# A change to a kernel

A Trainium2 kernel in raw Bass. Each change is traced through the code before it is run; then its result is given, and at the end why.

## The inputs

From the reference program:

~~~python
D_MODEL = 1024
BATCH = 1
SEQ = 512
DEPTH = 1
HEAD_DIM = 64
A_Q_HEADS = 6
A_KV_HEADS = 2
A_GROUPS = A_Q_HEADS // A_KV_HEADS
B_Q_HEADS = 6
B_KV_HEADS = 2
B_GROUPS = B_Q_HEADS // B_KV_HEADS
M_HEADS = 4
N_MEM = 256
GRID_W = 64
Q_BLOCK = 128
WINDOW = 128
ROPE_THETA = 10000.0
N_BRANCHES = 3
N_EXPERTS = 32
TOP_K = 4
D_EXPERT = D_MODEL
SWIGLU_ALPHA = 1.702
SWIGLU_LIMIT = 7.0
MOE_BLOCK = 128
EPS = 1e-6
A_Q = A_Q_HEADS * HEAD_DIM
A_KV = A_KV_HEADS * HEAD_DIM
B_Q = B_Q_HEADS * HEAD_DIM
B_KV = B_KV_HEADS * HEAD_DIM
M_Q = M_HEADS * HEAD_DIM
GATE_W = N_BRANCHES * D_MODEL
IN_WIDTH = A_Q + 2 * A_KV + B_Q + 2 * B_KV + M_Q + GATE_W
kernel_name = "hybrid_gated_gqa_window_memory_moe_encoder"
_drawn_inputs = setup_inputs
def setup_inputs(seed: int = 0) -> dict:
    key = jax.random.key(seed)
    ks = jax.random.split(key, 24)
    f32 = jnp.float32
    w = lambda k, shape, fan_in: jax.random.normal(k, shape, f32) * fan_in ** -0.5
    gain = lambda k, shape: 1.0 + 0.02 * jax.random.normal(k, shape, f32)
    small = lambda k, shape, sc: sc * jax.random.normal(k, shape, f32)
    L = DEPTH
    return {
        "x": jax.random.normal(ks[0], (BATCH, SEQ, D_MODEL), f32),
        "mem": jax.random.normal(ks[1], (BATCH, N_MEM, D_MODEL), f32),
        "norm_mix": gain(ks[2], (L, D_MODEL)),
        "w_in": w(ks[3], (L, D_MODEL, IN_WIDTH), D_MODEL),
        "q_norm_a": gain(ks[4], (L, HEAD_DIM)),
        "k_norm_a": gain(ks[5], (L, HEAD_DIM)),
        "sink_b": small(ks[6], (L, B_Q_HEADS), 0.5),
        "norm_mem": gain(ks[7], (L, D_MODEL)),
        "w_mem_kv": w(ks[8], (L, D_MODEL, 2 * M_Q), D_MODEL),
        "w_branch_a": w(ks[9], (L, A_Q, D_MODEL), A_Q),
        "w_branch_b": w(ks[10], (L, B_Q, D_MODEL), B_Q),
        "w_branch_m": w(ks[11], (L, M_Q, D_MODEL), M_Q),
        "w_out": w(ks[12], (L, D_MODEL, D_MODEL), D_MODEL),
        "norm_ffn": gain(ks[13], (L, D_MODEL)),
        "w_router": w(ks[14], (L, D_MODEL, N_EXPERTS), D_MODEL),
        "b_router": small(ks[15], (L, N_EXPERTS), 0.01),
        "w_gate_up": w(ks[16], (L, N_EXPERTS, D_MODEL, 2 * D_EXPERT), D_MODEL),
        "b_gate_up": small(ks[17], (L, N_EXPERTS, 2 * D_EXPERT), 0.02),
        "w_down": w(ks[18], (L, N_EXPERTS, D_EXPERT, D_MODEL), D_EXPERT),
        "b_down": small(ks[19], (L, N_EXPERTS, D_MODEL), 0.02),
        "norm_final": gain(ks[20], (D_MODEL,)),
    }
def setup_inputs(seed=0):
    import zlib
    import numpy as np
    out = dict(_drawn_inputs(seed))
    spreads = {}
    factors = {'norm_mix': 3.018,
     'q_norm_a': 6.422,
     'k_norm_a': 7.023,
     'sink_b': 61.576,
     'norm_mem': 5.471,
     'b_gate_up': 18.361,
     'b_down': 21.312,
     'norm_final': 8.678,
     'norm_ffn': 4.428,
     'b_router': 6.634}
    for name, (base, spread) in spreads.items():
        noise = np.random.default_rng([zlib.crc32(name.encode()), seed]).standard_normal(out[name].shape)
        drawn = base * np.exp(spread * noise) if base else spread * noise
        out[name] = __import__('jax').numpy.asarray(drawn.astype(out[name].dtype))
    for name, factor in factors.items():
        out[name] = (out[name] * factor).astype(out[name].dtype)
    return out
~~~

## The kernel

This version passes the check below. Parts that the changes do not touch are left out, as marked.

~~~python
from contextlib import ExitStack
import numpy as np
import concourse.bass as bass
from concourse import mybir
ALU = mybir.AluOpType
ACT = mybir.ActivationFunctionType
AX_X = mybir.AxisListType.X
F32 = mybir.dt.float32
F32R = mybir.dt.float32r
BF16 = mybir.dt.bfloat16
I32 = mybir.dt.int32
U32 = mybir.dt.uint32
P = 128
D = 1024
SEQ = 512
TB = SEQ // P
KD = D // P
# ... lines 18 to 25 left out
SCALE = HD ** -0.5
MASKED = -1e30
N_EXP = 32
TOP_K = 4
ALPHA = 1.702
LIMIT = 7.0
SLOTS = 96
QUARTER = 32
TRIOS = SLOTS // QUARTER
QCOLS = D // 4
# ... lines 36 to 44 left out
COLS = 512
# ... lines 46 to 67 left out
    before = (p[:, None] < p[None, :]).astype(np.float32)
# ... lines 69 to 71 left out
    engine, depth = p // 8, 2 * (p % 4) + p % 8 // 4
# ... lines 73 to 77 left out
    def __init__(self, eng, sem, start=0):
        self.eng, self.sem, self.n = eng, sem, start
# ... lines 80 to 85 left out
def encoder_kernel(nc, x, mem, norm_mix, w_in, q_norm_a, k_norm_a, sink_b, norm_mem, w_mem_kv,
# ... lines 87 to 89 left out
    with ctx:
        KIB = 1024
        base = -(-nc.sbuf_base // 32) * 32
        ctx.enter_context(nc.sbuf_tensor("whole_sbuf", [P, (nc.sbuf_usable_end - base - 64) // 4], F32))
        def sb(name, shape, dt, at):
            return nc.alloc_sbuf_tensor_at(name, shape, dt, offset=base + at)
        def sem(name):
            return ctx.enter_context(nc.semaphore(name))
# ... lines 98 to 157 left out
        bias_all = sb("bias_all", [P, N_EXP, 2, 8], F32, 202 * KIB)
        bias_sb = sb("bias_sb", [P, 2, QCOLS], F32, 204 * KIB)
# ... lines 160 to 169 left out
        before = small("before", [P, P], F32)
# ... lines 171 to 212 left out
        xt = sb("xt", [P, TRIOS, KD, QUARTER], F32, 160 * KIB)
        slot_table = sb("slot_table", [P, 2, NJ], F32, 164 * KIB)
        sum_rows = sb("sum_rows", [P, NJ, TRIOS], I32, 164 * KIB + 448)
        slot_gates = sb("slot_gates", [P, NJ, TRIOS], F32, 164 * KIB + 1120)
        xg = [sb(f"xg{i}", [P, D], F32, (166 + 4 * i) * KIB) for i in range(2)]
        xq = [sb(f"xq{i}", [P, TRIOS, QCOLS], F32, (166 + 4 * i) * KIB) for i in range(2)]
        act_t = sb("act_t", [P, KD * SLOTS], F32, 174 * KIB)
# ... lines 220 to 226 stand in the diff
        at = 192 * KIB
        job_table = small("job_table", [1, 2, 64], I32)
        mark_sb = small("mark_sb", [1, 1], F32)
        mark_act = small("mark_act", [1, 1], F32)
        sg_mark = small("sg_mark", [1, 1], F32)
        bias_now = small("bias_now", [P, 1, 16], F32)
# ... lines 233 to 235 left out
        limits = small("limits", [P, 3], F32)
# ... lines 237 to 249 left out
        y_hi_last = sb("y_hi_last", [P, TRIOS, QCOLS], F32R, 170 * KIB)
        y_lo_last = sb("y_lo_last", [P, TRIOS, QCOLS], F32R, 184 * KIB)
# ... lines 252 to 254 left out
        ps = ctx.enter_context(nc.psum_tensor("ps", [P, 8, 512], F32))
# ... lines 256 to 266 left out
        raw_in = [sem(f"raw_in{i}") for i in range(2)]
        first_in = sem("first_in")
        gu_in = [sem(f"gu_in{i}") for i in range(8)]
        dn_in = [sem(f"dn_in{i}") for i in range(2)]
# ... lines 271 to 278 stand in the diff
        pool_chain = sem("pool_chain")
        dve_chain = sem("dve_chain")
        sq_done = sem("sq_done")
# ... lines 282 to 319 left out
        h2_done = sem("h2_done")
# ... lines 321 to 340 left out
        hot_ready = sem("hot_ready")
# ... lines 342 to 346 left out
        table_ready = sem("table_ready")
# ... lines 348 to 366 left out
        under_limit = sem("under_limit")
        sg_ready = sem("sg_ready")
        l_ready = sem("l_ready")
        gs_ready = sem("gs_ready")
# ... lines 371 to 419 left out
        def split_high(act, u, parts=(0, 1)):
            if u >= 2:
                act.wait_ge(gemm_ps, GEMMS[u - 1])
            for n in parts:
                a, b = halves(u)[n]
                act.wait_ge(*((first_in, 16) if u == a == 0 else (raw_in[u % 2], RAW_BASE[u])))
                nc.scalar.activation(wh[u % 2][:, a * COLS:b * COLS], raw[u % 2][:, a * COLS:b * COLS],
                                     ACT.Copy).then_inc(wh_done, 1)
        def split_low(dve, u, parts=(0, 1)):
            for n in parts:
                a, b = halves(u)[n]
                dve.wait_ge(wh_done, 2 * u + n + 1)
                nc.vector.tensor_tensor(wl[u % 2][:, a * COLS:b * COLS], raw[u % 2][:, a * COLS:b * COLS],
                                        wh[u % 2][:, a * COLS:b * COLS].bitcast(F32), ALU.subtract).then_inc(wl_done, 1)
# ... lines 434 to 456 left out
        def stream(b, p):
            return KD + b * PARTS + p
        def wait_part(eng, i, m):
            eng.wait_ge(gemm_ps, i * (2 * PARTS) + (G1 + m + 1))
        block = ctx.enter_context(nc.Block())
        @block.sync
        def _(sp):
# ... lines 464 to 470 left out
            sp.dma_start(kview(raw[0], KD, COLS)[:, 0:mid, :], w_in_k[:, 0:mid, 0:COLS]).then_inc(first_in, 16)
            for t in range(TB):
                sp.dma_start(x_sb[:, t, 0:COLS], x[0, t * P:(t + 1) * P, 0:COLS]).then_inc(x_left_in[t], 16)
            for t in range(TB):
                sp.dma_start(x_sb[:, t, COLS:], x[0, t * P:(t + 1) * P, COLS:]).then_inc(x_right_in[t], 16)
            sp.dma_start(kview(raw[0], KD, COLS)[:, mid:, :], w_in_k[:, mid:, 0:COLS]).then_inc(raw_in[0], 16)
# ... lines 477 to 480 left out
            for h in range(8):
                gain = q_norm_a if h < N_Q else k_norm_a
                sp.dma_start(head_gain[:, h, :], gain.to_broadcast([P, HD])).then_inc(rope_in, 16)
            sp.dma_start(sinks[:], sink_b.to_broadcast([P, N_Q])).then_inc(rope_in, 16)
# ... lines 485 to 490 left out
            sp.dma_start(ffn_gain[:], norm_ffn.to_broadcast([P, D])).then_inc(router_in, 16)
            sp.wait_ge(gemm_ps, GEMMS[16])
            sp.dma_start(router_w[:], w_router[0].rearrange("(k p) e -> p k e", p=P)).then_inc(router_in, 16)
            sp.dma_start(router_b[:], b_router.to_broadcast([P, N_EXP])).then_inc(router_in, 16)
# ... lines 495 to 512 left out
            for t in range(TB):
                sp.wait_ge(x2_done, TB + t + 1)
                sp.dma_start(x_rows[t * P:(t + 1) * P, :], x2[:, t, :]).then_inc(rows_out, 16)
                sp.wait_ge(h2_done, t + 1)
# ... lines 517 to 519 left out
            sp.wait_ge(table_ready, 1)
# ... lines 521 to 528 left out
            with sp.Fori(0, pairs_but_one) as i:
                for b in range(2):
# ... lines 531 to 535 left out
                    for m in range(DN_PAIRS):
                        wait_part(sp, i, stream(b, KD + 2 * m + 1))
                        load_dn(e_dn, m)
            e_last = sp.value_load(job_table[0:1, 0, bass.ds(pairs_but_one * 2 + 1, 1)], min_val=0, max_val=N_EXP - 1)
            wait_part(sp, pairs_but_one, stream(0, KD - 1))
            for t in range(TB):
                sp.dma_start(down_bias[N_EXP * t:N_EXP * (t + 1), :], b_down[0]).then_inc(down_bias_in, 16)
            for m in range(DN_PAIRS):
                wait_part(sp, pairs_but_one, stream(0, KD + 2 * m + 1))
                load_dn(e_last, m)
            sp.wait_ge(act_ready, pairs_but_one * 2 + 2)
            sp.dma_start(final_gain[:], norm_final.rearrange("(a n) -> a n", a=1).to_broadcast([P, D])).then_inc(fgain_in, 16)
# ... lines 548 to 553 left out
            for n in range(2):
                sp.wait_ge(out_ready, TB + n)
                sp.dma_start(out[0, SEQ - P:SEQ, n * COLS:(n + 1) * COLS], xf[:, TB - 1, n * COLS:(n + 1) * COLS]).then_inc(out_done, 16)
            sp.wait_ge(out_done, 16 * (TB + 1))
        @block.scalar
        def _(act):
# ... lines 560 to 564 left out
            for n in range(2):
                split_high(act, 0, (n,))
                for k in range(n * KD // 2, (n + 1) * KD // 2):
                    act.wait_ge(tr_ps, k + 1)
                    nc.scalar.activation(h_hi[:, k, :], ps[:, k, :], ACT.Identity, scale=gains[:, k:k + 1]).then_inc(h_hi_done, 1)
# ... lines 570 to 581 left out
            def take_mem():
                for q in range(KD // 2):
                    act.wait_ge(tr_ps, KD + q + 1)
                    for k in (2 * q, 2 * q + 1):
                        ins = nc.scalar.activation(mem_hi[:, k, :], ps[:, 4 + q, (k % 2) * N_MEM:(k % 2 + 1) * N_MEM], ACT.Identity,
                                                   scale=gains[:, KD + k:KD + k + 1])
# ... lines 588 to 608 left out
            def take_item(n):
# ... lines 610 to 612 left out
                nc.scalar.activation(k_t[:] if kind == "k" else q_t[:, slot, :], ps[:, bank, :], ACT.Copy).then_inc(qk_done, 1)
            def exps(s):
# ... lines 615 to 619 left out
                for g in range(2):
                    nc.scalar.activation(probs[:, 2 * (s % 2) + g, 0:w], ps[:, 2 * (s % 2) + g, 0:w], ACT.Exp, bias=neg_max[:, s % 2, g:g + 1],
                                         scale=SCALE, accum_out=row_sum[:, s % 2, g:g + 1]).then_inc(exp_done, 1)
# ... lines 623 to 625 left out
            def take_probs_t(s):
# ... lines 627 to 630 left out
                for g in range(2):
                    act.wait_ge(pt_ps, 2 * s + g + 1)
                    nc.scalar.activation(probs_t[:, s % 2, g, lo:hi, :], ps[:, 4 + g, 0:(hi - lo) * P].rearrange("p (c q) -> p c q", q=P),
                                         ACT.Copy).then_inc(pt_done, 1)
            def take_y(n):
                act.wait_ge(y_ps, TB * (n + 1))
                nc.scalar.activation(y_t[:, TWO_HEADS[n][2], :], ps[:, 6 + n % 2, :], ACT.Copy).then_inc(y_done, 1)
            for h in range(2):
                act.dma_start(bias_all[:, :, h, :], b_gate_up[0].rearrange("e (h p c) -> h p e c", h=2, c=8)[h]).then_inc(bias_all_in, 16)
# ... lines 640 to 642 left out
            for s in range(STEPS):
                if s + 1 < STEPS:
                    exps(s + 1)
                if s == 0:
                    act.wait_ge(gemm_ps, GEMMS[4])
                    take_proj(3, lambda t: [(kv_mem[:, t, :], 0, COLS)], row=TB)
# ... lines 649 to 657 left out
            nc.scalar.activation(y_hi[:], y_t[:], ACT.Copy).then_inc(y_hi_done, 1)
            def take_merged(ks):
                for k in ks:
                    act.wait_ge(mt_ps, k + 1)
                    nc.scalar.activation(h_hi[:, k, :], ps[:, k, :], ACT.Copy).then_inc(m_hi_done, 1)
            for i in range(6):
                g = 4 + 2 * i
                for t in range(TB):
                    act.wait_ge(gemm_ps, GEMMS[g] + t + 1)
                    if i:
                        act.wait_ge(gated_done, TB * (i - 1) + t + 1)
                    nc.scalar.activation(gate_sb[:, t, :], ps[:, t, :], ACT.Sigmoid, scale=row_rstd[:, t:t + 1]).then_inc(gate_done, 1)
                if i == 5:
                    take_merged(range(KD // 2))
# ... lines 672 to 677 stand in the diff
                    act.wait_ge(sq2_done, t)
                dump = 2
                if t == TB - 1:
                    act.wait_ge(top_ready, TB - 1)
# ... lines 682 to 687 left out
            def take_x2(t):
# ... lines 689 to 691 left out
                nc.scalar.activation(x2_t[:, 4:8, :], ps[:, 1, :].rearrange("p (k m) -> p k m", k=4),
                                     ACT.Copy).then_inc(x2t_a, 1)
            for t in range(TB):
                square(t)
                if t < TB - 1:
                    take_x2(t)
                root(t)
            for t in range(TB):
# ... lines 700 to 728 stand in the diff
                for b in range(2):
# ... lines 730 to 745 stand in the diff
            nc.scalar.activation(mark_act[:], ones[0:1, 0:1], ACT.Sqrt).then_inc(last_gate_kept, 1)
            act.wait_ge(last_gate_kept, 1)
            act.wait_ge(gate_kept, pairs_but_one * 2 + 2)
            wait_part(act, pairs_but_one, stream(0, PARTS + DN_PARTS - 1))
            for g in range(TRIOS):
                nc.scalar.activation(y_hi_last[:, g, :], ps[:, 4 + g, 0:QCOLS], ACT.Copy,
                                     scale=y_gate[:, 1, g:g + 1]).then_inc(y_hi_ready, 1)
            for t in range(TB):
# ... lines 754 to 756 left out
                else:
                    act.wait_ge(last_ps, TB)
                    rows = ps[:, 4:8, 0:QCOLS]
# ... lines 760 to 762 left out
                nc.scalar.activation(f_rt[:, t:t + 1], f_ss[:, t:t + 1], ACT.Sqrt, bias=limits[:, 2:3], scale=1.0 / D).then_inc(frt_ready, 1)
        @block.gpsimd
        def _(pool):
# ... lines 766 to 773 left out
            def keep_gather_row(s, j):
                nc.gpsimd.tensor_tensor(gather_row[:, s:s + 1, :], sum_rows[:, bass.ds(j, 1), :], no_rows[:].rearrange("p (a g) -> p a g", a=1),
                                        ALU.add).then_inc(rows_kept, 1)
            def keep_sum_row(s, j):
                nc.gpsimd.tensor_tensor(sum_row[:, s:s + 1, :], sum_rows[:, bass.ds(j, 1), :], no_rows[:].rearrange("p (a g) -> p a g", a=1),
                                        ALU.add).then_inc(rows_kept, 1)
            def gather(s, rows):
                nc.gpsimd.indirect_dma_start(out=xg[s][:], out_offset=None, in_=h2_rows,
                                             in_offset=bass.IndirectOffsetOnAxis(ap=rows, axis=0),
                                             bounds_check=SEQ - 1, oob_is_err=False).then_inc(xg_in[s], 16)
            def gather_quarters(s):
                for g in range(TRIOS):
                    nc.gpsimd.indirect_dma_start(out=xq[s][:, g, :], out_offset=None, in_=h2_rows.rearrange("r (q n) -> (r q) n", q=4),
                                                 in_offset=bass.IndirectOffsetOnAxis(ap=gather_row[:, s, g:g + 1], axis=0),
                                                 bounds_check=4 * SEQ - 1, oob_is_err=False).then_inc(xg_in[s], 16)
            def add_rows(s):
                for g in range(TRIOS):
                    nc.gpsimd.indirect_dma_start(out=x_rows.rearrange("r (q n) -> (r q) n", q=4),
                                                 out_offset=bass.IndirectOffsetOnAxis(ap=sum_row[:, s, g:g + 1], axis=0),
                                                 in_=y_sb[:, g, :], in_offset=None, bounds_check=4 * SEQ - 1, oob_is_err=False,
                                                 compute_op=ALU.add).then_inc(added, 16)
            pool.dma_start(x_rows[SEQ:SEQ + SLOTS, :], x[0, 0:SLOTS, :]).then_inc(added, 16)
            pool.wait_ge(h2_done, TB)
            nc.gpsimd.memset(limits[:, 0:1], LIMIT)
            nc.gpsimd.memset(limits[:, 1:2], LIMIT_SIG)
            nc.gpsimd.memset(limits[:, 2:3], EPS).then_inc(limits_ready, 1)
# ... lines 800 to 845 left out
        def _(dve):
# ... lines 847 to 858 left out
            nc.vector.tensor_scalar(row_ms[:, 0:6], row_ss[:, 0:6], 1.0 / D, EPS, ALU.mult, ALU.add).then_inc(ms_ready, 1)
# ... lines 860 to 873 left out
            nc.vector.tensor_scalar(head_ss[:], head_ss[:], 1.0 / HD, EPS, ALU.mult, ALU.add).then_inc(ms_ready, 1)
# ... lines 875 to 907 left out
            def maxima(s):
# ... lines 909 to 915 left out
                if kind == "b":
                    dve.wait_ge(max_ready, s + 1)
                    nc.vector.tensor_tensor(sink_arg[:, s % 2, :], neg_max[:, s % 2, :], of_pair(sinks, j), ALU.add).then_inc(arg_ready, 1)
# ... lines 919 to 948 left out
            for i in range(6):
# ... lines 950 to 955 left out
                for t in range(TB):
# ... lines 957 to 967 left out
                    nc.vector.tensor_tensor(m, m, gated[:, t % 2, :], ALU.add).then_inc(merge_done, 1)
# ... lines 969 to 972 left out
            def add_x(n, t):
                dve.wait_ge(gemm_ps, GEMMS[16 + n] + t + 1)
                v = x2[:, t, n * COLS:(n + 1) * COLS]
                nc.vector.tensor_tensor(v, v, ps[:, 4 * n + t, :], ALU.add).then_inc(x2_done, 1)
            def norm_h2(t):
                dve.wait_ge(sq2_done, t + 1)
                nc.vector.tensor_scalar(row_ms[:, t:t + 1], row_ss[:, t:t + 1], 1.0 / D, EPS, ALU.mult, ALU.add).then_inc(ms2_ready, 1)
                dve.wait_ge(rt2_ready, t + 1)
                step.link(nc.vector.reciprocal(row_rstd[:, t:t + 1], row_rt[:, t:t + 1]))
                nc.vector.scalar_tensor_tensor(out=h2[:, t, :], in0=x2[:, t, :], scalar=row_rstd[:, t:t + 1], in1=ffn_gain[:],
                                               op0=ALU.mult, op1=ALU.mult).then_inc(h2_done, 1)
# ... lines 984 to 992 left out
            def take_top(t):
                dve.wait_ge(lg_ps, t + 1)
                bank = LOGITS_BANK[t]
                step.link(nc.vector.scalar_tensor_tensor(out=logits[:, t, :], in0=ps[:, bank, 0:N_EXP], scalar=row_rstd[:, t:t + 1], in1=router_b[:],
                                                         op0=ALU.mult, op1=ALU.add))
# ... lines 998 to 1001 left out
                else:
                    step.link(ins)
                    step.inc(nc.vector.tensor_tensor(taken_0[:, t + 1:t + 2], taken_0[:, t:t + 1], chosen_0[:, t:t + 1], ALU.add))
                step.inc(nc.vector.max_index(top_i[:, t, :], top_v[:, t, :], logits[:, t, :]))
                nc.vector.tensor_scalar(top_neg[:, t:t + 1], top_v[:, t, 0:1], -1.0, None, ALU.mult).then_inc(top_ready, 1)
            experts = counter[:, 0:N_EXP].rearrange("p (e k) -> p e k", k=1).to_broadcast([P, N_EXP, TOP_K])
# ... lines 1008 to 1010 left out
            def choose(t):
                step.link(nc.vector.tensor_tensor(one_hot[:, t, :, :], experts,
                                                  top_if[:, t:t + 1, 0:TOP_K].to_broadcast([P, N_EXP, TOP_K]), ALU.is_equal))
                step.link(nc.vector.tensor_reduce(chosen[:, t, :], one_hot[:, t, :, :], AX_X, ALU.add))
                ins = nc.vector.tensor_tensor(chosen_sum[:, t + 1, :], chosen_sum[:, t, :], chosen[:, t, :], ALU.add)
# ... lines 1016 to 1021 left out
            dve.wait_ge(const_in, 32)
            nc.vector.tensor_tensor(router_g[:], router_w[:], gains[:, 2 * KD:3 * KD].rearrange("p (k a) -> p k a", a=1).to_broadcast([P, KD, N_EXP]),
                                    ALU.mult).then_inc(router_g_ready, 1)
            step.inc(nc.vector.memset(chosen_sum[:, 0, :], 0.0))
# ... lines 1026 to 1031 stand in the diff
            for t in range(TB):
                add_x(1, t)
                take_x2(t)
                norm_h2(t)
# ... lines 1036 to 1042 left out
            step.link(nc.vector.scalar_tensor_tensor(out=rank_0[:], in0=ps[:, 7, 0:TB], scalar=1.0, in1=chosen_0[:], op0=ALU.add, op1=ALU.mult))
            nc.vector.tensor_tensor(slot_hot_0[:], slot_of[:, 1:2, :].to_broadcast([P, TB, P]),
                                    rank_0[:].rearrange("p (t a) -> p t a", a=1).to_broadcast([P, TB, P]), ALU.is_equal).then_inc(hot_0_ready, 1)
# ... lines 1046 to 1048 left out
            nc.vector.scalar_tensor_tensor(out=gather_row_0[:, 0:1], in0=row_miss_0[:], scalar=-1.0, in1=ps[:, 2, 0:1],
                                           op0=ALU.add, op1=ALU.add).then_inc(row_0_ready, 1)
# ... lines 1051 to 1054 left out
            step.link(nc.vector.tensor_reduce(blocks[:], count_gt[:].rearrange("p m e -> p e m"), AX_X, ALU.add))
            step.link(nc.vector.tensor_scalar(blocks[:, 0:1], blocks[:, 0:1], 1.0, None, ALU.max))
            step.link(nc.vector.tensor_tensor_scan(blocks_end[:], ones[:, 0:N_EXP], blocks[:], 0.0, ALU.mult, ALU.add))
            nc.vector.tensor_tensor(blocks_start[:], blocks_end[:], blocks[:], ALU.subtract).then_inc(blocks_ready, 1)
            step.inc(nc.vector.tensor_scalar(job_table[0:1, 1, 1:2], blocks_end[0:1, N_EXP - 1:N_EXP], 0.5, -0.75, ALU.mult, ALU.add))
# ... lines 1060 to 1065 stand in the diff
            nc.vector.tensor_tensor(job_hot[:], job_ge[:], job_lt[:], ALU.mult).then_inc(hot_ready, 1)
            for t in range(TB):
                step.inc(nc.vector.tensor_tensor(place_hot[:, t, :, :], one_hot[:, t, :, :],
                                                 place[:, t, :].rearrange("p (e k) -> p e k", k=1).to_broadcast([P, N_EXP, TOP_K]), ALU.mult))
            dve.wait_ge(hot_ps, 1)
            step.link(nc.vector.tensor_copy(job_table[0:1, 0, 0:NJ], ps[0:1, 3, 0:NJ]))
            nc.vector.memset(table_end[:], 0.0).then_inc(table_ready, 1)
            for t in range(TB):
                step.inc(nc.vector.tensor_reduce(dest[:, t * TOP_K:(t + 1) * TOP_K], place_hot[:, t, :, :].rearrange("p e k -> p k e"), AX_X, ALU.add))
            dve.wait_ge(dve_chain, step.n)
            step.link(nc.vector.tensor_scalar(dest_job[:], dest[:], 1.0 / SLOTS, 0.5 / SLOTS - 0.5, ALU.mult, ALU.add))
            step.link(nc.vector.tensor_copy(dest_jobf[:], dest_job[:]))
            step.inc(nc.vector.scalar_tensor_tensor(out=dest_slot[:], in0=dest_jobf[:], scalar=-float(SLOTS), in1=dest[:],
                                                    op0=ALU.mult, op1=ALU.add))
            dve.wait_ge(top_exp, TB)
            step.link(nc.vector.reciprocal(top_inv[:], top_sum[:]))
            step.inc(nc.vector.tensor_tensor(dest_vals[:, :, 1].rearrange("p (t k) -> p t k", t=TB), top_e[:],
                                             top_inv[:].rearrange("p (t a) -> p t a", a=1).to_broadcast([P, TB, TOP_K]), ALU.mult))
            def number_hots():
                dve.wait_ge(dve_chain, step.n)
                dve.wait_ge(rows_out, 16 * (1 + 2 * TB))
                nc.vector.tensor_tensor(job_hots[:], counter[:, 0:NJ].rearrange("p (a j) -> p a j", a=1).to_broadcast([P, CHOICES, NJ]),
                                        dest_jobf[:].rearrange("p (c a) -> p c a", a=1).to_broadcast([P, CHOICES, NJ]), ALU.is_equal).then_inc(hots_ready, 1)
                nc.vector.tensor_tensor(slot_hot[:], slot_of[:, 0:1, :].to_broadcast([P, CHOICES, P]),
                                        dest_slot[:].rearrange("p (c a) -> p c a", a=1).to_broadcast([P, CHOICES, P]), ALU.is_equal).then_inc(hots_ready, 1)
                step.link(nc.vector.tensor_tensor(place_hot[:], one_hot[:], dest_vals[:, :, 1].rearrange("p (t e k) -> p t e k", t=TB, e=1)
                                                  .to_broadcast([P, TB, N_EXP, TOP_K]), ALU.mult))
                nc.vector.tensor_reduce(gate_e[:], place_hot[:], AX_X, ALU.add).then_inc(gate_e_ready, 1)
            def take_slots():
# ... lines 1095 to 1097 left out
                nc.vector.scalar_tensor_tensor(out=slot_rows[:], in0=row_miss[:], scalar=-1.0, in1=ps[:, 5, 0:NJ],
                                               op0=ALU.add, op1=ALU.add).then_inc(slots_ready, 1)
                nc.vector.scalar_tensor_tensor(out=slot_table[:, 0, :], in0=row_miss[:], scalar=-1.0, in1=ps[:, 5, 0:NJ],
                                               op0=ALU.add, op1=ALU.add).then_inc(slot_table_ready, 1)
            def take_sum_rows():
# ... lines 1103 to 1105 left out
                nc.vector.tensor_scalar(sum_rows[:], parts[:, 0, :, :], 4.0, cols[:, 5:6], ALU.mult, ALU.add).then_inc(sum_rows_ready, 1)
            def turn_act(j):
                dve.wait_ge(act_ready, j + 1)
                nc.vector.transpose(act_t[:], act_sb[:]).then_inc(act_t_done, 1)
# ... lines 1110 to 1128 stand in the diff
                nc.vector.scalar_tensor_tensor(out=act_sb[:].rearrange("p (c x) -> p x c", c=KD), in0=lin_sb[:].rearrange("p g (i c) -> p (g i) c", c=KD),
                                               scalar=1.0, in1=sg_sb[:].rearrange("p g (i c) -> p (g i) c", c=KD),
                                               op0=ALU.add, op1=ALU.mult).then_inc(act_ready, 1)
            def take_y(j, b):
                dve.wait_ge(gate_kept, j + 1)
                dve.wait_ge(added, j * (16 * TRIOS) + 16)
                nc.vector.tensor_tensor(y_sb[:], ps[:, 3:3 + TRIOS, 0:QCOLS], y_gate[:, b, :].rearrange("p (g a) -> p g a", a=1).to_broadcast([P, TRIOS, QCOLS]),
                                        ALU.mult).then_inc(y_ready, 1)
            number_hots()
            nc.vector.tensor_copy(same_slot[:].rearrange("p g (q t) -> p g q t", q=4),
                                  ident[:].rearrange("p (t g q) -> p g q t", g=4, q=1)[:, 0:TRIOS, :, :].to_broadcast([P, TRIOS, 4, QUARTER])).then_inc(same_slot_ready, 1)
# ... lines 1140 to 1148 stand in the diff
            pairs_but_one = dve.value_load(job_table[0:1, 1, 1:2], min_val=MIN_PAIRS - 1, max_val=NJ // 2 - 1)
# ... lines 1150 to 1168 stand in the diff
            for t in range(TB):
                nc.vector.tensor_scalar(last_row[:, t, :], sum_row[:, 1, :], cols[:, 5:6], -4.0 * P * t, ALU.subtract, ALU.add).then_inc(last_row_ready, 1)
            dve.wait_ge(last_row_ready, TB)
            for t in range(TB):
# ... lines 1173 to 1175 left out
            wait_part(dve, pairs_but_one, stream(0, PARTS - 1))
# ... lines 1177 to 1180 left out
            for g in range(TRIOS):
                dve.wait_ge(y_hi_ready, g + 1)
                nc.vector.scalar_tensor_tensor(out=y_lo_last[:, g, :], in0=ps[:, 4 + g, 0:QCOLS], scalar=y_gate[:, 1, g:g + 1],
                                               in1=y_hi_last[:, g, :].bitcast(F32), op0=ALU.mult, op1=ALU.subtract).then_inc(y_lo_ready, 1)
            dve.wait_ge(fgain_in, 16)
            def add_last(t):
# ... lines 1187 to 1189 left out
                nc.vector.tensor_tensor(v, v, ps[:, 4 * (t % 2):4 * (t % 2) + 4, 0:QCOLS], ALU.add).then_inc(xf_ready, 1)
# ... lines 1191 to 1202 left out
            for n in range(2):
                cols_n = slice(n * COLS, (n + 1) * COLS)
                nc.vector.scalar_tensor_tensor(out=xf[:, TB - 1, cols_n].rearrange("p (h n) -> p h n", h=2), in0=ps[:, 4 + 2 * n:6 + 2 * n, 0:QCOLS],
# ... lines 1206 to 1208 left out
        def _(pe):
# ... lines 1210 to 1213 left out
            def gemm(u, hi, lo, free, ks=None, ready=None, between=None):
# ... lines 1215 to 1217 left out
                h_w, l_w = kview(wh[u % 2], n_k, COLS), kview(wl[u % 2], n_k, COLS)
# ... lines 1219 to 1462 left out
            nc.tensor.matmul(ps[:, 0, 0:(TB + 1) * N_EXP], ones[:], chosen_sum[:].rearrange("p t e -> p (t e)"), start=True, stop=False,
                             skip_group_check=True)
            nc.tensor.matmul(ps[:, 0, 0:P], before[:], chosen[:].rearrange("p t e -> p (t e)"), start=False, stop=True,
                             skip_group_check=True).then_inc(place_ps, 1)
# ... lines 1467 to 1471 left out
            pe.wait_ge(hot_ready, 1)
            nc.tensor.matmul(ps[0:1, 3, 0:NJ], cols[0:N_EXP, 6:7], job_hot[:], start=True, stop=True).then_inc(hot_ps, 1)
            stay_awake(4)
            def slot_tables(k):
                if k == 2:
# ... lines 1477 to 1482 left out
                    for t in range(TB):
                        for q in range(4):
                            last = nc.tensor.matmul(ps[QUARTER * q:QUARTER * (q + 1), 4, t * P:(t + 1) * P], gate_e[:, t, :], ident[:], start=True, stop=True, skip_group_check=True)
# ... lines 1486 to 1490 left out
            def spread_slots():
                pe.wait_ge(slot_table_ready, 1)
                pe.wait_ge(same_slot_ready, 1)
                for g in range(TRIOS):
                    last = nc.tensor.matmul(ps[:, 3, g * 2 * NJ:(g + 1) * 2 * NJ], same_slot[:, g, :], slot_table[:].rearrange("p v j -> p (v j)"),
                                            start=True, stop=True, skip_group_check=True)
                last.then_inc(sum_ps, 1)
            def quarter(q):
                return slice(QUARTER * q, QUARTER * (q + 1))
            def act_part(k, g):
# ... lines 1501 to 1506 stand in the diff
                        pe.wait_ge(gu_in[s * GU_PAIRS + k // 2], loads * 16)
                    for g in range(TRIOS):
# ... lines 1509 to 1515 stand in the diff
                pe.wait_ge(y_ready, j + 1)
                pe.wait_ge(act_t_done, j + 1)
                for c in range(DN_PARTS):
                    if c % 2 == 0:
                        pe.wait_ge(dn_in[c // 2], j * 16 + 16)
                    for h in range(2):
                        for g in range(TRIOS):
                            for q in range(4):
                                last = nc.tensor.matmul(ps[quarter(q), bank + g, 0:QCOLS], act_part(2 * c + h, g),
                                                        dn_w[c][:, h * D + q * QCOLS:h * D + (q + 1) * QCOLS],
                                                        start=c == 0 and h == 0, stop=c == DN_PARTS - 1 and h == 1, skip_group_check=True)
# ... lines 1527 to 1530 left out
            pe.wait_ge(table_ready, 1)
            gate_up(0, 0, 1, slot_tables)
            pe.wait_ge(xg_in[1], 16)
            turn_tokens(1)
            spread_slots()
            pairs_but_one = pe.value_load(job_table[0:1, 1, 1:2], min_val=MIN_PAIRS - 1, max_val=NJ // 2 - 1)
# ... lines 1537 to 1549 stand in the diff
                return ps[:, 4 * (t % 2) + q, 0:QCOLS]
            def down_biases(t):
                for q in range(4):
                    if t == 0 and q == 3:
                        pe.wait_ge(y_ready, j + 2)
                    nc.tensor.matmul(last_part(t, q), gate_t[quarter(q), t, :], down_bias[quarter(q), q * QCOLS:(q + 1) * QCOLS],
                                     start=True, stop=False, skip_group_check=True)
            def last_rows(t):
                for y_part, ready in ((y_hi_last, y_hi_ready), (y_lo_last, y_lo_ready)):
                    for g in range(TRIOS):
                        pe.wait_ge(ready, g + 1)
                        for q in range(4):
                            last = nc.tensor.matmul(last_part(t, q), token_hot[quarter(q), g, t, :], y_part[quarter(q), g, :],
                                                    start=False, stop=y_part is y_lo_last and g == TRIOS - 1, skip_group_check=True)
# ... lines 1564 to 1570 stand in the diff
            last_rows(0)
            for t in range(1, TB):
                if t >= 2:
                    pe.wait_ge(xf_ready, t - 1)
                down_biases(t)
                if t == TB - 1:
                    pe.wait_ge(xf_in[t], 16)
                    for q in range(4):
                        nc.tensor.matmul(last_part(t, q), ident[:], xf[:, t, q * QCOLS:(q + 1) * QCOLS], start=False, stop=False, skip_group_check=True)
# ... lines 1580 to 1596 left out
~~~

## The check

Each version is built for the chip and then run in the instruction-level simulator with its race detector on. The run must end, and the outputs must be finite and agree with the reference within bounds. A version can fail by a data race, a semaphore race, a deadlock, NaN or inf, wrong values, a read of memory that it has not written, or a refusal by the build. The simulator fills memory that was never written with NaN and refuses most reads of bytes that still belong to an earlier tile.

## Change 1, to the kernel above

~~~diff
--- before.py
+++ after.py
@@ -220,7 +220,6 @@
         lin_sb = sb("lin_sb", [P, TRIOS, QCOLS], F32, 177 * KIB)
         sg_sb = sb("sg_sb", [P, TRIOS, QCOLS], F32, 180 * KIB)
         act_sb = sb("act_sb", [P, KD * SLOTS], F32, 184 * KIB)
-        gate_in = sb("gate_in", [P, TRIOS, QCOLS], F32, 184 * KIB)
         same_slot = sb("same_slot", [P, TRIOS, P], F32, 196 * KIB)
         slot_of = sb("slot_of", [P, 2, P], F32, 201 * KIB)
         y_sb = sb("y_sb", [P, TRIOS, QCOLS], F32, 188 * KIB)
@@ -271,8 +270,7 @@
         bias_all_in = sem("bias_all_in")
         bias_kept = sem("bias_kept")
         bias_turned = sem("bias_turned")
-        gate_added = sem("gate_added")
-        lin_added = sem("lin_added")
+        seeded = sem("seeded")
         x2_in = sem("x2_in")
         router_in = sem("router_in")
         ones_ready = sem("ones_ready")
@@ -672,6 +670,8 @@
                 split_high(act, g + 2)
                 split_high(act, g + 3)
             take_merged(range(KD // 2, KD))
+            def keep_bias(e):
+                nc.scalar.activation(bias_now[:], bias_all[:, e, :, :].rearrange("p e h c -> p e (h c)"), ACT.Copy).then_inc(bias_kept, 1)
             def square(t):
                 act.wait_ge(x2_done, TB + t + 1)
                 if t:
@@ -700,29 +700,42 @@
                 act.wait_ge(top_ready, t + 1)
                 nc.scalar.activation(top_e[:, t, :], top_v[:, t, 0:TOP_K], ACT.Exp, bias=top_neg[:, t:t + 1],
                                      accum_out=top_sum[:, t:t + 1]).then_inc(top_exp, 1)
+            act.wait_ge(bias_all_in, 32)
+            act.wait_ge(h2_done, TB)
+            keep_bias(slice(0, 1))
             def take_xt(j):
                 act.wait_ge(x_ps, j + 1)
                 nc.scalar.activation(xt[:].rearrange("p g k t -> p k g t"),
                                      ps[:, 6:8, :].rearrange("p h n -> p (h n)").rearrange("p (k t g) -> p k g t", k=KD, g=4)[:, :, 0:TRIOS, :],
                                      ACT.Copy).then_inc(xt_done, 1)
             def sigmoid(j):
-                act.wait_ge(gate_added, j + 1)
-                nc.scalar.activation(sg_sb[:], gate_in[:], ACT.Relu, bias=limits[:, 0:1], scale=-1.0).then_inc(under_limit, 1)
+                nc.scalar.activation(sg_sb[:], ps[:, 0:TRIOS, 0:QCOLS], ACT.Relu, bias=limits[:, 0:1], scale=-1.0).then_inc(under_limit, 1)
                 act.wait_ge(under_limit, j + 1)
                 nc.scalar.activation(sg_sb[:], sg_sb[:], ACT.Sigmoid, bias=limits[:, 1:2], scale=-ALPHA).then_inc(sg_ready, 1)
-            def keep_bias(e):
-                nc.scalar.activation(bias_now[:], bias_all[:, e, :, :].rearrange("p e h c -> p e (h c)"), ACT.Copy).then_inc(bias_kept, 1)
+            def seed(j):
+                act.wait_ge(bias_turned, j + 1)
+                if not isinstance(j, int) or j:
+                    act.wait_ge(l_ready, j)
+                nc.scalar.activation(ps[:, 0:TRIOS, QCOLS:2 * QCOLS], bias_sb[:, 1:2, :].to_broadcast([P, TRIOS, QCOLS]), ACT.Copy).then_inc(seeded, 1)
+                if not isinstance(j, int) or j:
+                    act.wait_ge(gs_ready, j)
+                nc.scalar.activation(ps[:, 0:TRIOS, 0:QCOLS], bias_sb[:, 0:1, :].to_broadcast([P, TRIOS, QCOLS]), ACT.Copy).then_inc(seeded, 1)
             def keep_gate(j, b):
                 nc.scalar.activation(y_gate[:, b:b + 1, :], slot_gates[:, bass.ds(j, 1), :], ACT.Copy).then_inc(gate_kept, 1)
+            act.wait_ge(hot_ready, 1)
+            seed(0)
             act.wait_ge(limits_ready, 1)
-            act.wait_ge(bias_all_in, 32)
-            keep_bias(slice(0, 1))
             take_xt(0)
+            act.wait_ge(table_ready, 1)
+            e = act.value_load(job_table[0:1, 0, 1:2], min_val=0, max_val=N_EXP - 1)
+            keep_bias(bass.ds(e, 1))
             act.wait_ge(gate_t_ps, 1)
             nc.scalar.activation(gate_t[:].rearrange("p t n -> p (t n)"), ps[:, 4, :], ACT.Copy).then_inc(gate_t_ready, 1)
             nc.scalar.activation(sg_mark[:], ones[0:1, 0:1], ACT.Sigmoid)
+            wait_part(act, 0, KD - 1)
             sigmoid(0)
             take_xt(1)
+            seed(1)
             act.wait_ge(sum_rows_ready, 1)
             pairs_but_one = act.value_load(job_table[0:1, 1, 1:2], min_val=MIN_PAIRS - 1, max_val=NJ // 2 - 1)
             with act.Fori(0, pairs_but_one) as i:
@@ -730,16 +743,16 @@
                     j = i * 2 + b
                     act.wait_ge(y_ready, j + 1)
                     keep_gate(j, b)
-                    act.wait_ge(bias_turned, j + 1)
-                    e = act.value_load(job_table[0:1, 0, bass.ds(j + 1, 1)], min_val=0, max_val=N_EXP - 1)
+                    act.wait_ge(bias_turned, j + 2)
+                    e = act.value_load(job_table[0:1, 0, bass.ds(j + 2, 1)], min_val=0, max_val=N_EXP - 1)
                     keep_bias(bass.ds(e, 1))
                     act.wait_ge(act_ready, j + 1)
+                    wait_part(act, i, stream(b, KD - 1))
                     sigmoid(j + 1)
+                    seed(j + 2)
             keep_gate(pairs_but_one * 2, 0)
-            act.wait_ge(bias_turned, pairs_but_one * 2 + 1)
-            e = act.value_load(job_table[0:1, 0, bass.ds(pairs_but_one * 2 + 1, 1)], min_val=0, max_val=N_EXP - 1)
-            keep_bias(bass.ds(e, 1))
             act.wait_ge(act_ready, pairs_but_one * 2 + 1)
+            wait_part(act, pairs_but_one, stream(0, KD - 1))
             sigmoid(pairs_but_one * 2 + 1)
             act.wait_ge(y_ready, pairs_but_one * 2 + 1)
             keep_gate(pairs_but_one * 2 + 1, 1)
@@ -1026,6 +1039,10 @@
             step.inc(nc.vector.memset(taken_0[:, 0:1], 0.0))
             step.inc(nc.vector.tensor_scalar(dest_vals[:, :, 0].rearrange("p (t k) -> p t k", t=TB),
                                              cols[:, 0:TB].rearrange("p (t a) -> p t a", a=1).to_broadcast([P, TB, TOP_K]), 1.0, None, ALU.add))
+            def turn_bias(j):
+                dve.wait_ge(bias_kept, j + 1)
+                nc.vector.transpose(bias_sb[:].rearrange("p h (i c) -> p h c i", c=8),
+                                    bias_now[:].rearrange("p a (h c) -> p h c a", h=2).to_broadcast([P, 2, 8, QUARTER])).then_inc(bias_turned, 1)
             dve.wait_ge(x2_in, 16 * TB)
             for t in range(TB):
                 add_x(0, t)
@@ -1060,6 +1077,7 @@
             dve.wait_ge(blocks_ready, 1)
             step.link(nc.vector.scalar_tensor_tensor(out=place[:], in0=blocks_start[:].rearrange("p (a e) -> p a e", a=1).to_broadcast([P, TB, N_EXP]), scalar=float(SLOTS),
                                                      in1=ps[:, 0, 0:P].rearrange("p (t e) -> p t e", t=TB), op0=ALU.mult, op1=ALU.add))
+            turn_bias(0)
             dve.wait_ge(blocks_ps, 1)
             step.inc(nc.vector.tensor_tensor(job_ge[:], counter[0:N_EXP, 0:NJ], ps[0:N_EXP, 1, P:P + NJ], ALU.is_ge))
             step.link(nc.vector.tensor_tensor(job_lt[:], counter[0:N_EXP, 0:NJ], ps[0:N_EXP, 1, 0:NJ], ALU.is_lt))
@@ -1110,19 +1128,12 @@
             def turn_quarters(s, m):
                 dve.wait_ge(xg_in[s], m * (16 * TRIOS) + (16 + 16 * TRIOS))
                 nc.vector.transpose(xt[:].rearrange("p g k t -> p (g k) t"), xq[s][:].rearrange("p g (i k) -> p g k i", k=KD)).then_inc(xt_done, 1)
-            def turn_bias(j):
-                dve.wait_ge(bias_kept, j + 1)
-                nc.vector.transpose(bias_sb[:].rearrange("p h (i c) -> p h c i", c=8),
-                                    bias_now[:].rearrange("p a (h c) -> p h c a", h=2).to_broadcast([P, 2, 8, QUARTER])).then_inc(bias_turned, 1)
-            def add_bias(j):
-                dve.wait_ge(bias_turned, j + 1)
-                nc.vector.tensor_tensor(gate_in[:], ps[:, 0:TRIOS, 0:QCOLS], bias_sb[:, 0:1, :].to_broadcast([P, TRIOS, QCOLS]), ALU.add).then_inc(gate_added, 1)
-                nc.vector.tensor_tensor(lin_sb[:], ps[:, 0:TRIOS, QCOLS:2 * QCOLS], bias_sb[:, 1:2, :].to_broadcast([P, TRIOS, QCOLS]), ALU.add).then_inc(lin_added, 1)
+            def clamp(j):
+                dve.wait_ge(under_limit, j + 1)
+                nc.vector.tensor_scalar(lin_sb[:], ps[:, 0:TRIOS, QCOLS:2 * QCOLS], LIMIT, -LIMIT, ALU.min, ALU.max).then_inc(l_ready, 1)
             def activate(j):
-                dve.wait_ge(lin_added, j + 1)
-                nc.vector.tensor_scalar(lin_sb[:], lin_sb[:], LIMIT, -LIMIT, ALU.min, ALU.max).then_inc(l_ready, 1)
                 dve.wait_ge(sg_ready, j + 1)
-                nc.vector.scalar_tensor_tensor(out=sg_sb[:], in0=gate_in[:], scalar=LIMIT, in1=sg_sb[:],
+                nc.vector.scalar_tensor_tensor(out=sg_sb[:], in0=ps[:, 0:TRIOS, 0:QCOLS], scalar=LIMIT, in1=sg_sb[:],
                                                op0=ALU.min, op1=ALU.mult).then_inc(gs_ready, 1)
                 dve.wait_ge(l_ready, j + 1)
                 dve.wait_ge(gs_ready, j + 1)
@@ -1140,9 +1151,10 @@
             dve.wait_ge(limits_ready, 1)
             nc.vector.memset(table_end[:], 0.0).then_inc(y_ready, 1)
             take_slots()
-            turn_bias(0)
+            dve.wait_ge(seeded, 2)
+            turn_bias(1)
             wait_part(dve, 0, KD - 1)
-            add_bias(0)
+            clamp(0)
             activate(0)
             turn_act(0)
             take_sum_rows()
@@ -1150,19 +1162,19 @@
             with dve.Fori(0, pairs_but_one) as i:
                 for b in range(2):
                     j = i * 2 + b
-                    turn_bias(j + 1)
+                    dve.wait_ge(seeded, j * 2 + 4)
+                    turn_bias(j + 2)
                     wait_part(dve, i, stream(b, KD - 1))
                     dve.wait_ge(act_t_done, j + 1)
-                    add_bias(j + 1)
+                    clamp(j + 1)
                     activate(j + 1)
                     turn_quarters(b, i)
                     wait_part(dve, i, stream(b, PARTS - 1))
                     take_y(j, b)
                     turn_act(j + 1)
-            turn_bias(pairs_but_one * 2 + 1)
             wait_part(dve, pairs_but_one, stream(0, KD - 1))
             dve.wait_ge(act_t_done, pairs_but_one * 2 + 1)
-            add_bias(pairs_but_one * 2 + 1)
+            clamp(pairs_but_one * 2 + 1)
             activate(pairs_but_one * 2 + 1)
             dve.wait_ge(act_ready, pairs_but_one * 2 + 2)
             dve.wait_ge(rows_kept, pairs_but_one * 4 + 3)
@@ -1501,6 +1513,7 @@
                 return act_t[:, k * SLOTS + QUARTER * g:k * SLOTS + QUARTER * (g + 1)]
             def gate_up(j, s, loads, between):
                 pe.wait_ge(xt_done, j + 1)
+                pe.wait_ge(seeded, j * 2 + 2)
                 for k in range(KD):
                     w = gu_w[s * KD + k]
                     if k % 2 == 0:
@@ -1509,7 +1522,7 @@
                         for q in range(4):
                             last = nc.tensor.matmul(ps[quarter(q), g, :], xt[:, g, k, :],
                                                     w.rearrange("p (h n) -> p h n", h=2)[:, :, q * QCOLS:(q + 1) * QCOLS],
-                                                    start=k == 0, stop=k == KD - 1, skip_group_check=True)
+                                                    start=False, stop=k == KD - 1, skip_group_check=True)
                     last.then_inc(gemm_ps, 1)
                     between(k)
             def down(j, bank, between):
@@ -1537,13 +1550,11 @@
             with pe.Fori(0, pairs_but_one) as i:
                 for b in range(2):
                     j = i * 2 + b
-                    pe.wait_ge(lin_added, j + 1)
                     gate_up(j + 1, 1 - b, i + 1 + b, lambda k: None)
                     if b == 0:
                         pe.wait_ge(sum_rows_ready, 1)
                     down(j, 3, lambda q: None)
             j = pairs_but_one * 2
-            pe.wait_ge(lin_added, j + 1)
             gate_up(j + 1, 1, pairs_but_one + 1, lambda k: None)
             down(j, 3, lambda q: None)
             def last_part(t, q):
@@ -1564,7 +1575,8 @@
                 last.then_inc(last_ps, 1)
             pe.wait_ge(gate_t_ready, 1)
             pe.wait_ge(down_bias_in, 16 * TB)
-            pe.wait_ge(lin_added, pairs_but_one * 2 + 2)
+            pe.wait_ge(l_ready, pairs_but_one * 2 + 2)
+            pe.wait_ge(gs_ready, pairs_but_one * 2 + 2)
             down_biases(0)
             down(j + 1, 4, lambda q: None)
             pe.wait_ge(token_hot_ready, TB * TRIOS)
~~~

### Trace

1. Hunks in diff order.
- `gate_in` (184 KiB) goes; `act_sb` keeps that address.
- Semaphores `gate_added` and `lin_added` go; `seeded` appears.
- `keep_bias` is defined earlier; its first call follows `h2_done` and `bias_all_in`.
- `sigmoid` reads `ps[:, 0:TRIOS, 0:QCOLS]` (banks 0-2). New `seed(j)` has ScalarE copy `bias_sb` into banks 0-2, columns 256:512 then 0:256, two increments.
- The scalar loop gains `wait_part`, `seed(j + 2)`, and a bias index `j + 2`.
- `turn_bias` moves up; `turn_bias(0)` precedes the `blocks_ps` wait.
- `add_bias` goes; `clamp` reads columns 256:512 of banks 0-2; `activate` reads columns 0:256.
- The vector loop waits on `seeded`, then calls `turn_bias(j + 2)`.
- `gate_up` waits `seeded >= j*2+2` and uses `start=False`; `lin_added` waits go, and the tail waits on `l_ready` and `gs_ready`.

2. Can the first bias chain lock up? ScalarE runs `keep_bias(slice(0, 1))` (`bias_kept` 1). VectorE `turn_bias(0)` waits 1 and sets `bias_turned` 1. `seed(0)` waits `hot_ready` 1 and `bias_turned` 1, then sets `seeded` 2. VectorE reaches `hot_ready` after `turn_bias(0)`, and nothing before it there waits on `seeded`. `gate_up(0)` waits `seeded >= 2`. No cycle.

3. Next trips. ScalarE: `keep_bias(e)` for job 1 gives `bias_kept` 2; VectorE waits `seeded` 2, then `turn_bias(1)` gives `bias_turned` 2. `seed(1)` waits `bias_turned` 2, `l_ready` 1, `gs_ready` 1, giving `seeded` 4. Loop at j=0: VectorE waits `seeded >= 4`, and `turn_bias(2)` waits `bias_kept` 3; ScalarE supplies it after `y_ready` 1 (the `table_end` memset) and `bias_turned` 2. `seed(2)` waits `bias_turned` 3, `l_ready` 2, `gs_ready` 2, giving 6. At j=5: `seeded` 14, `bias_kept` 8, `seed(7)` waits 8 and 7. The last trip, with n = 2·pairs_but_one, has j = n-1: `seed(n+1)` gives `seeded` 2n+4, and the tail `gate_up(n+1)` waits 2n+4. Counts agree.

4. Are `bias_now` and `bias_sb` overwritten too soon? Each later `keep_bias` follows `bias_turned` for the previous value; inside the loop it waits `j + 2`. Each `turn_bias` follows both increments of the preceding seed (`j * 2 + 4`). Closed by those waits. Any earlier owners of 204-206 KiB would lie in lines left out, so the new early write there cannot be fully judged.

5. Can PE overwrite gate or linear values before they are read? `gate_up(j+1)` waits `seeded >= 2j+4`; the second half of `seed(j+1)` follows `gs_ready` j+1 and the first half follows `l_ready` j+1. Both reads have ended, so the removal of `lin_added` is covered. The tail `down_biases(0)` writes banks 0-3 and waits on both semaphores at n+2, and `y_ready` at j+2 for bank 3. Closed.

6. Does ScalarE's new PSUM read meet VectorE in the same bank? `sigmoid` runs Relu on banks 0-2 columns 0:256 and increments `under_limit`. `clamp` reads columns 256:512 of those banks, but waits `under_limit >= j+1`. Those two are ordered.

7. Does the seed's first half meet VectorE's gate read? Take job 0. ScalarE order: Relu, Sigmoid (`sg_ready` 1), `take_xt(1)`, `seed(1)`. The first half of `seed(1)` waits `bias_turned` 2, which VectorE gave before `clamp(0)`, and `l_ready` 1, which `clamp(0)` gave. It then writes `ps[:, 0:TRIOS, QCOLS:2 * QCOLS]`. The `gs_ready` wait stands after this write. VectorE's `activate(0)` waits `sg_ready` 1 and reads `ps[:, 0:TRIOS, 0:QCOLS]`. No wait orders that read against the seed's first write. Here `take_xt(1)` lies between on ScalarE, which may hide the overlap by time but orders nothing.

8. Now the loop, job j+1=1. ScalarE: Sigmoid (`sg_ready` 2), then directly `seed(2)`: `bias_turned` 3 is already present, since `turn_bias(2)` precedes `clamp(1)` on VectorE, and `l_ready` 2 comes from that clamp. VectorE at the same moment is released by `sg_ready` 2 and reads columns 0:256 of banks 0-2. ScalarE writes columns 256:512 of the same three banks on all 128 partitions. The page on PSUM in the Trainium skill states that a ScalarE and a VectorE access to one bank and 32-partition quadrant collide, even at disjoint columns, with wrong reads and dropped writes. Both instructions are freed by the same event and both walk banks 0, 1, 2, so overlap is the expected schedule. This is an unordered bank conflict in each loop trip.

9. Does `start=False` really add onto the seed in job 0? The seed is a ScalarE write, and the same page says such writes do not set the written bits, so a matmul without the first flag overwrites where a bit is clear. Bank 0 was last used in the printed code by the matmul `ps[:, 0, 0:(TB + 1) * N_EXP]` with `start=True`: it clears the whole bank and sets only columns 0:160. The following matmul covers 0:128. Columns 160:512 of bank 0 are then clear, unless an unseen matmul (`stay_awake`, lines 1467-1471) sets them. On the printed lines, k=0 of `gate_up(0)` overwrites the seed there, and job 0 loses bias for token trio 0, with bias spread about 0.02·18.361 = 0.37. Later jobs find all 512 columns set by job 0, so they add properly. This is a second fault, finite wrong values.

10. Remaining places. Stepped and broadcast ScalarE input into fp32 PSUM is legal, and each operand has dtype F32. `seed(0)` follows `hot_ready`, after the vector reads of bank 0 (`place`) and bank 1 (`job_ge`, `job_lt`). `stay_awake(4)` is defined in lines left out, so its bank against `seed(0)` stays open. `table_ready` precedes the first `value_load`. The loop's index `j + 2` reaches n+1, the last job, within the 64-entry table.

11. Weighing: counts close and no deadlock appears. Two faults stand. The lost seed bits of job 0 would show only as values compared at the end. The seed's first half against `activate`'s read of the same banks has no ordering in any job that is followed by a seed, and the race detector would meet it during the run. The forecast is a PSUM bank conflict, with wrong values as the fallback.

Verdict before the run: it fails with a data race (chance of passing: 8 in 100).

### Result

The version failed with a data race.

~~~text
PsumBankConflict: PSUM bank conflict (core 0): Activation WRITE(ps) and the earlier DVE READ(ps) both use PSUM bank 0, partitions 0-31, and nothing orders them: the earlier instruction is DVE instruction #461 and engine Activation is only synchronized with DVE instructions through #460.
Prior Instruction I-2573 : DVE TensorScalarPtr wait:S[sg_ready]>=1 out=[dt.float32@sg_sb_174_set:[[768, 128], [1, 768]]] in=[dt.float32@ps_set:[[4096, 128], [512, 3], [1, 256]], 7, dt.float32@sg_sb_174_set:[[768, 128], [1, 768]]] op0=AluOpType.min reverse0=False op1=AluOpType.mult reverse1=False apply_transpose=False is_tensor_scalar_addr=False is_scalar_tensor_tensor=True is_tensor_tensor_scan=False negate_second_output=False  update:S[gs_ready]++1
Current Instruction I-1261 : ACT Activation wait:S[l_ready]>=1 out=[dt.float32@ps_set+256:[[4096, 128], [512, 3], [1, 256]]] in=[dt.float32@bias_sb_109_set+256:[[512, 128], [0, 3], [1, 256]], 0, 1, 0] func=ActivationFunctionType.Copy  update:S[seeded]++1
~~~

## Trying a fix

Step 7 found it: I-1261 is the first write of `seed(1)`, released by `l_ready` 1, and I-2573, DVE #461, is the gate read of `activate(0)`, signalled by `gs_ready`. Step 8 is its loop form. Step 9's cleared bits also need mending, before `seed(0)`.

~~~diff
--- before.py
+++ after.py
@@ -717,11 +717,10 @@
                 if not isinstance(j, int) or j:
                     act.wait_ge(l_ready, j)
+                    act.wait_ge(gs_ready, j)
                 nc.scalar.activation(ps[:, 0:TRIOS, QCOLS:2 * QCOLS], bias_sb[:, 1:2, :].to_broadcast([P, TRIOS, QCOLS]), ACT.Copy).then_inc(seeded, 1)
-                if not isinstance(j, int) or j:
-                    act.wait_ge(gs_ready, j)
                 nc.scalar.activation(ps[:, 0:TRIOS, 0:QCOLS], bias_sb[:, 0:1, :].to_broadcast([P, TRIOS, QCOLS]), ACT.Copy).then_inc(seeded, 1)
             def keep_gate(j, b):
                 nc.scalar.activation(y_gate[:, b:b + 1, :], slot_gates[:, bass.ds(j, 1), :], ACT.Copy).then_inc(gate_kept, 1)
-            act.wait_ge(hot_ready, 1)
+            act.wait_ge(hot_ps, 1)
             seed(0)
             act.wait_ge(limits_ready, 1)
@@ -1483,4 +1482,7 @@
             stay_awake(3)
             pe.wait_ge(hot_ready, 1)
+            for g in range(TRIOS):
+                for q in range(4):
+                    nc.tensor.matmul(ps[:, g, q * P:(q + 1) * P], ident[:], ident[:], start=q == 0, stop=q == 3, skip_group_check=True)
             nc.tensor.matmul(ps[0:1, 3, 0:NJ], cols[0:N_EXP, 6:7], job_hot[:], start=True, stop=True).then_inc(hot_ps, 1)
             stay_awake(4)
~~~

Both halves of each later seed now follow both VectorE reads, and `activate` waits on no later seed, so no cycle arises. Twelve identity matmuls set every bit of banks 0-2; `hot_ps` orders `seed(0)` after them, so job 0 adds onto its bias. The new risk is a left-out use of those banks near `hot_ready`, or early reuse of the bias tiles' bytes. No count changes. Chance of passing: 80 in 100.

The patched version passed the check.

The run confirms the reordered `gs_ready` wait in the simulator; the patched version was not run on a chip. It cures the race and gives up the overlap of a seed's first half with the gate read. The twelve matmuls and the wait on `hot_ps` are extra order not proven necessary: "Step 9's cleared bits also need mending" guesses at left-out lines, on which step 9 itself made the bits depend.

## Why change 1 failed

The Trainium skill's PSUM page decides: two engines in one bank and quadrant at the same time collide even at disjoint columns. Before the change VectorE alone emptied these banks in `add_bias`, and `sigmoid` read `gate_in` in SBUF. On a chip, by that page, an overlap would give an error status and mostly wrong data for the read, while a write colliding only with a read landed intact; not run.

The trace in hindsight. Step 7 decided it: its pair is the one in the message. Step 8 extends it correctly to the loop, though the run stopped before that. Its "dropped writes" does not fit this pair: the page says that a write colliding only with a read landed intact, so the harm is to the read.

Step 9's "job 0 loses bias for token trio 0" and step 11's "Two faults stand" are not borne out. The failing run ended at the race, and the patched version sets the written bits itself before `seed(0)`, so its pass cannot show a loss without them. Step 9 argued from the printed matmuls and left open whether an unseen one sets those bits.

Steps 4 and 10 leave doubts on unseen lines: any early owners of 204 to 206 KiB, and the bank of `stay_awake`. The patched version keeps the early bias write and the place of `stay_awake`, and it passes.

To carry over. When a change brings two of TensorE, ScalarE and VectorE to one PSUM bank and quadrant, check that something orders each access of one engine against each access of the other, reads and accesses to other columns included.
